# A change to a kernel

A Trainium2 kernel in raw Bass. Each change is traced through the code before it is run; then its result is given, and at the end why.

## The inputs

From the reference program:

~~~python
D_MODEL = 1024
BATCH = 1
SEQ = 512
DEPTH = 2
GRID_W = 64
CTX_LEN = 256
N_MIXERS = 4
N_PER_TYPE = tuple(len(range(m, DEPTH, N_MIXERS)) for m in range(N_MIXERS))
NORM_EPS = 1e-6
CHUNK = 64
HG_DK = 128
HG_HEADS = D_MODEL // HG_DK
HG_DV = D_MODEL // HG_HEADS
HG_WIDTH = HG_HEADS * HG_DK
AT_HD = 64
AT_HEADS = D_MODEL // AT_HD
AT_KV_HEADS = AT_HEADS // 4
AT_GROUP = AT_HEADS // AT_KV_HEADS
AT_Q_DIM = AT_HEADS * AT_HD
AT_KV_DIM = AT_KV_HEADS * AT_HD
AT_QKV_DIM = AT_Q_DIM + 2 * AT_KV_DIM
AT_WINDOW = 128
AT_BLOCK = 128
ROPE_BASE = 10000.0
AXIS_DIM = AT_HD // 2
RT_DK = 256
RT_HEADS = D_MODEL // RT_DK
RT_DV = 2 * RT_DK
RT_QK_DIM = RT_HEADS * RT_DK
RT_V_DIM = RT_HEADS * RT_DV
RT_IN_DIM = 2 * RT_QK_DIM + 2 * RT_V_DIM
RW_HEAD = 64
RW_HEADS = D_MODEL // RW_HEAD
RW_DECAY_LORA = max(32, int(round(1.8 * D_MODEL ** 0.5 / 32)) * 32)
RW_AAA_LORA = max(32, int(round(1.8 * D_MODEL ** 0.5 / 32)) * 32)
RW_GN_EPS = 64e-5
D_FF = 2816
F32 = jnp.float32
~~~

The reference program's inputs, by name, type and shape:

~~~text
x: float32 [1, 512, 1024]
c: float32 [1, 1024]
ctx: float32 [1, 256, 1024]
c_ctx: float32 [1024]
ada_w: float32 [2, 1024, 6144]
ada_b: float32 [2, 6144]
norm1_g: float32 [2, 1024]
norm2_g: float32 [2, 1024]
ffn_w_up: float32 [2, 1024, 5632]
ffn_conv_w: float32 [2, 3, 3, 2816]
ffn_conv_b: float32 [2, 2816]
ffn_w_down: float32 [2, 2816, 1024]
hg_w_in: float32 [1, 1024, 5120]
hg_lb_logits: float32 [3, 1024]
hg_norm_g: float32 [1, 128]
hg_w_out: float32 [1, 1024, 1024]
at_w_qkv: float32 [1, 1024, 1536]
at_b_qkv: float32 [1, 1536]
at_sink: float32 [1, 16]
at_w_out: float32 [1, 1024, 1024]
rt_w_in: float32 [0, 1024, 6144]
rt_decay_exp: float32 [0, 2, 4]
rt_w_out: float32 [0, 2048, 1024]
rw_mix: float32 [0, 6, 1024]
rw_w_rkv: float32 [0, 3, 1024, 1024]
rw_w0: float32 [0, 2, 1024]
rw_w1: float32 [0, 2, 1024, 64]
rw_w2: float32 [0, 2, 64, 1024]
rw_a0: float32 [0, 2, 1024]
rw_a1: float32 [0, 2, 1024, 64]
rw_a2: float32 [0, 2, 64, 1024]
rw_g1: float32 [0, 1024, 160]
rw_g2: float32 [0, 160, 1024]
rw_k_k: float32 [0, 1024]
rw_k_a: float32 [0, 1024]
rw_r_k: float32 [0, 16, 64]
rw_ln_w: float32 [0, 1024]
rw_ln_b: float32 [0, 1024]
rw_w_out: float32 [0, 1024, 1024]
final_norm_g: float32 [1024]
~~~

## The kernel

This version passes the check below. Parts that the changes do not touch are left out, as marked.

~~~python
from contextlib import ExitStack
import concourse.bass as bass
from concourse import mybir
F32 = mybir.dt.float32
F32R = mybir.dt.float32r
BF16 = mybir.dt.bfloat16
U8 = mybir.dt.uint8
ALU = mybir.AluOpType
ACT = mybir.ActivationFunctionType
AX = mybir.AxisListType
P = 128
D = 1024
KC = D // P
CTX, LAT = 256, 512
TOK = CTX + LAT
NCH = TOK // P
CCH = CTX // P
FF = 2816
FC = FF // P
GROUPS = (8, 8, 6)
HEADS = 8
GRID_H, GRID_W = LAT // 64, 64
EPS = 1e-6
LEVELS = 7
AT_SCALE = 64 ** -0.5
FWD = list(range(NCH))
BWD = list(range(CCH - 1, -1, -1)) + list(range(NCH - 1, CCH - 1, -1))
# ... lines 28 to 30 left out
HG_HALVES = [(slice(HG0, 512), slice(0, 384)), (slice(512, HG1), slice(384, TOK))]
T_HG, T_HGO = 0, 5 * HEADS
T_FF0 = T_HGO + KC
FF_TILES = 2 * FC + len(GROUPS) * KC
T_AT = T_FF0 + FF_TILES
T_ATO = T_AT + 12
T_FF1 = T_ATO + KC
TILES = T_FF1 + FF_TILES
ADA_GROUPS = 24
ADA_FIRST = 4
NB = 3
AHEAD = 2
SH1, SC1, G1, SH2, SC2, G2 = range(6)
SMALL = {}
# ... lines 45 to 49 left out
NSMALL = _at
class Tally:
    def __init__(self, base=0):
        self.n = base
    def add(self, n=1):
        self.n += n
        return self
    def now(self, back=0):
        return self.n - back
    def some(self, back=0):
        return self.n - back > 0
    def times(self, m, plus):
        return m * self.n + plus
    def half(self, back=0, unit=1):
        return unit * ((self.n - back + 1) // 2)
def trunk(nc, small_in, x_in, ada_in, w_in, ident_in, masks_in, rope_in, rot_in, tri_in, out):
    ctx = ExitStack()
    with ctx:
        def sb(name, shape, dt=F32, scope=ctx):
            return scope.enter_context(nc.sbuf_tensor(name, shape, dt))
        def sem(name):
            return ctx.enter_context(nc.semaphore(name))
        X = sb("X", [P, KC, TOK])
        HH = sb("HH", [P, KC, TOK], F32R)
        HL = sb("HL", [P, KC, TOK], F32R)
        Y = sb("Y", [P, KC, TOK])
        with ExitStack() as s:
            WR = [sb(f"WR{i}", [P, KC, P], F32, s) for i in range(NB)]
        WL = [sb(f"WL{i}", [P, KC, P], F32R) for i in range(NB)]
        WH = [sb(f"WH{i}", [P, KC, P], F32R) for i in range(NB)]
        AR = [sb(f"ada_raw{i}", [P, 2, 512]) for i in range(4)]
        ident = sb("ident", [P, P])
        ones = sb("ones", [P, 1])
        eps_t = sb("eps_t", [P, 1])
        masks = sb("masks", [P, LEVELS + 1, P], U8)
        small = sb("small", [P, NSMALL])
        sig_c = sb("sig_c", [P, KC, 2])
        silu_w = sb("silu_w", [P, KC, 32])
# ... lines 88 to 96 left out
        def part(name):
            a, b = SMALL[name]
            return small[:, a:b]
        c_in = part("c").rearrange("p (k v) -> p k v", v=2)
        ada_b = part("ada_b")
# ... lines 102 to 109 left out
        with ExitStack() as s:
            FD = [sb(f"FD{i}", [P, 2, TOK], F32, s) for i in range(2)]
            KK = [sb(f"KK{i}", [P, 2, TOK], F32, s) for i in range(2)]
            QQ = [sb(f"QQ{i}", [P, 2, TOK], F32, s) for i in range(2)]
            Q = sb("Q", [P, TOK], F32, s)
            VT = sb("VT", [P, TOK], F32, s)
            V = sb("V", [P, TOK], F32, s)
            RF = sb("RF", [P, TOK], F32, s)
            RB = sb("RB", [P, TOK], F32, s)
            PS = sb("PS", [P, TOK], F32, s)
            SF = sb("SF", [P, NCH - 1, P], F32, s)
            SB = sb("SB", [P, NCH - 1, P], F32, s)
            KL = [sb(f"KL{i}", [P, TOK], F32, s) for i in range(2)]
        with ExitStack() as s:
            GH = sb("GH", [P, max(GROUPS), TOK], F32R, s)
            GL = sb("GL", [P, max(GROUPS), TOK], F32R, s)
            UW = (GRID_H + 2) * (GRID_W + 2)
            UP = [sb(f"UP{i}", [P, UW + CTX + 2], F32, s) for i in range(2)]
            ACC = [sb(f"ACC{i}", [P, TOK], F32, s) for i in range(2)]
            row2 = sb("row2", [P, 512], F32, s)
        with ExitStack() as s:
            KH = sb("KH", [P, TOK], F32R, s)
            KO = sb("KO", [P, TOK], F32R, s)
            QH = sb("QH", [P, 4, LAT], F32R, s)
            QO = sb("QO", [P, 4, LAT], F32R, s)
            AVT = sb("AVT", [P, TOK], F32, s)
            AV = sb("AV", [P, NCH, P], F32, s)
            RAW = [sb(f"RAW{i}", [P, LAT], F32, s) for i in range(2)]
            ROT = sb("ROT", [P, LAT], F32, s)
            PB = [sb(f"PB{i}", [P, 5 * P], F32, s) for i in range(3)]
            PT = [sb(f"PT{i}", [P, 5, 4, P], F32, s) for i in range(2)]
# ... lines 141 to 149 left out
        SLOT = [ctx.enter_context(nc.psum_tensor(f"slot{i}", [P, 1024], F32)) for i in range(2)]
        MA = ctx.enter_context(nc.psum_tensor("MA", [P, 1024], F32))
        MB = ctx.enter_context(nc.psum_tensor("MB", [P, 1024], F32))
        LAT_SLOTS = [t[:, a:a + LAT] for t in (SLOT[0], SLOT[1], MA) for a in (0, 512)]
        NS = len(LAT_SLOTS)
        mask_stage = Y[:, 6:8, :].rearrange("p c t -> p (c t)")[:, 0:(LEVELS + 1) * P]
        SQ = [Y[:, 0, :], Y[:, 1, :]]
        SSQ = Y[:, 2, :]
        NT = [Y[:, 3, :], Y[:, 4, :]]
# ... lines 159 to 165 left out
        tile_done = sem("tile_done")
# ... lines 167 to 193 left out
        BACK, FORE = 0, 1
        def ada_row(n):
            return row0 if n < ADA_FIRST else RB if n < ADA_FIRST + HEADS else row2
        def of_level(t, at, tokens, s):
            whole = t[:, :, :]
            return bass.AP(whole.tensor, whole.offset + at, [list(whole.ap[0]), [2 * s, tokens // (2 * s)], [TOK + s, 2], [1, s]])
        def half(t, plane, s, which):
            return t[:, plane, :].rearrange("p (n two s) -> p n two s", two=2, s=s)[:, :, which, :]
        def total(t, plane, s, which):
            return half(t, plane, s, which)[:, :, 0:1]
        def spread_totals(t, plane, s, which):
            return total(t, plane, s, which).to_broadcast([P, TOK // (2 * s), s])
        def padded(u):
            return u[:, 0:UW].rearrange("p (h w) -> p h w", w=GRID_W + 2), u[:, UW:]
        def window(bi):
            first = max(bi - 1, 0)
            return first, min(bi + 1, LAT // P - 1) - first + 1
        UNITS = [(bi, half, r) for bi in range(LAT // P) for half in range(2) for r in range(4)]
        def spans(layer_tokens):
            lat = (slice(PL0, PE0), slice(CTX, TOK), 0)
            return [(slice(PC0, PL0), slice(0, CTX), 1), lat] if layer_tokens == TOK else [lat]
# ... lines 215 to 231 left out
        PIECES = pieces_after()
        block = ctx.enter_context(nc.Block())
        @block.sync
        def _(sp):
            sp.dma_start(small[:, :], small_in).then_inc(small_in_done, 16)
            sp.dma_start(ident[:, :], ident_in).then_inc(ident_in_done, 16)
            sp.dma_start(X[:, :, :], x_in).then_inc(x_in_done, 16)
            for i in range(4):
                sp.dma_start(AR[i][:, :, :], ada_in[i].rearrange("p (f o) -> p f o", f=2)).then_inc(ada0_in[0], 16)
            for g in range(1, ADA_FIRST):
                sp.dma_start(AD0[:, 4 * g - 4:4 * g, :, :], ada_in[4 * g:4 * g + 4].rearrange("n p (f o) -> p n f o", f=2)).then_inc(ada0_in[g], 16)
            sp.dma_start(mask_stage, masks_in).then_inc(masks_in_done, 16)
            n = 4 * ADA_FIRST
            def load_piece(n):
                i = n - 4 * ADA_FIRST
                if i >= 4:
                    sp.wait_ge(pair_used, i // 2 - 1)
                sp.dma_start(AR[i % 4][:, :, :], ada_in[n].rearrange("p (f o) -> p f o", f=2)).then_inc(piece_in[i % 4], 16)
            for t in range(TILES):
                if t >= NB:
                    sp.wait_ge(tile_done, t - NB + 1)
                sp.dma_start(WR[t % NB][:, :, :], w_in[t]).then_inc(w_in_done[t % NB], 16)
                for _ in range(PIECES.get(t, 0)):
                    load_piece(n)
                    n += 1
                if t == T_AT + 1:
                    for s in range(2):
                        sp.wait_ge(evacuated[s], T_AT // 2)
                    sp.dma_start(rope[:, :, :], rope_in).then_inc(rope_done, 16)
                    sp.dma_start(rotm[:, :], rot_in).then_inc(rope_done, 16)
                    sp.dma_start(tri[:, :, :], tri_in).then_inc(rope_done, 16)
            for c in range(KC):
                sp.wait_ge(out_scaled, c + 1)
                sp.dma_start(out[:, c, :], Y[:, c, CTX:TOK]).then_inc(out_sent, 16)
            sp.wait_ge(out_sent, 16 * KC)
        @block.gpsimd
        def _(pool):
            def split_heads():
                pool.wait_ge(tile_done, T_HGO)
                for h in range(HEADS - 1):
                    pool.wait_ge(y_ready, h + 1)
                    pool.tensor_scalar(HH[:, h, :], Y[:, h, :], 1.0, 0.0, ALU.mult, ALU.add).then_inc(early_hi, 1)
                    pool.wait_ge(early_hi, h + 1)
                    pool.tensor_tensor(HL[:, h, :], Y[:, h, :], HH[:, h, :].bitcast(F32), ALU.subtract).then_inc(early_lo, 1)
            split_heads()
        @block.tensor
        def _(pe):
            mm = nc.tensor.matmul
            turn = nc.tensor.transpose
            tile, rows, pieces, stats, sums, parts = Tally(), Tally(), Tally(), Tally(), Tally(), Tally()
            def chunk(c):
                return slice(PC0 + c * P, PC0 + (c + 1) * P)
            def begin_tile(s):
                assert tile.now() % 2 == s
                tile.add()
                pe.wait_ge(w_split, tile.now())
                if tile.some(2):
                    pe.wait_ge(evacuated[s], tile.half(2))
            def products(s, half, k, hi, lo, kn=KC, hg=False):
                po, to = HG_HALVES[half] if hg else spans(TOK)[half][:2]
                w = tile.now(1) if (tile.now(1)) % 2 == s else tile.now(2)
                mm(SLOT[s][:, po], WH[w % NB][:, k, :], hi[:, k, to], start=(k == 0), stop=False)
                mm(SLOT[s][:, po], WH[w % NB][:, k, :], lo[:, k, to], start=False, stop=False)
                last = mm(SLOT[s][:, po], WL[w % NB][:, k, :], hi[:, k, to], start=False, stop=(k == kn - 1))
                if half == 1 and k == kn - 1:
                    last.then_inc(tile_done, 1)
            def half_tile(s, half, hi, lo, kn=KC, hg=False):
                for k in range(kn):
                    products(s, half, k, hi, lo, kn, hg)
            def first_tiles(tokens, tokens1=None, hg=False):
                for s in range(2):
                    begin_tile(s)
                done = parts.now()
                parts.add(KC)
                for k in range(KC):
                    pe.wait_ge(lo_ready, done + k + 1)
                    for s in range(2):
                        for half in range(2) if (tokens, tokens1 or tokens)[s] == TOK else (1,):
                            products(s, half, k, HH, HL, hg=hg)
            def full_tile(s, tokens, hi, lo, kn=KC, hg=False):
                begin_tile(s)
                if tokens == TOK:
                    half_tile(s, 0, hi, lo, kn, hg)
                half_tile(s, 1, hi, lo, kn, hg)
            def third_tile(tokens, hg=False):
                begin_tile(0)
                for k in range(KC):
                    for half in range(2) if tokens == TOK else (1,):
                        products(0, half, k, HH, HL, hg=hg)
            def more_tiles(pairs, tokens, hi, lo, kn=KC):
                for _ in range(pairs):
                    full_tile(0, tokens, hi, lo, kn)
                    full_tile(1, tokens, hi, lo, kn)
            def ada_turn():
                pe.wait_ge(ada_copied, rows.now())
                if rows.some(1):
                    pe.wait_ge(ada_ready, rows.now(1))
                for m in range(4):
                    last = mm(MB[:, 512 + 2 * m:514 + 2 * m], ada_row(rows.now(1))[:, m * P:(m + 1) * P], fold[:, :], start=True, stop=True)
                last.then_inc(ada_turned, 1)
            def ada_products(src, k):
                for f in range(4):
                    c = 2 * k + f
                    last = mm(MB[32 * f:32 * f + 32, 0:512], silu_w[:, c, :], src(f), start=(k == 0), stop=(k == 2))
                return last
            def ada_pair(k):
                i = pieces.now()
                pieces.add(2)
                for j in range(i, i + 2):
                    pe.wait_ge(piece_in[j % 4], 16 * (j // 4 + 1))
                ada_products(lambda f: AR[(i + f // 2) % 4][:, f % 2, :], k).then_inc(pair_used, 1)
                if k == 2:
                    rows.add()
            def ada_tiles(trips, tokens, hi, lo, kn=KC):
                for _ in range(trips):
                    for j in range(4):
                        begin_tile(j % 2)
                        half_tile(j % 2, 0, hi, lo, kn)
                        if j % 2:
                            ada_pair(j - 1)
                        half_tile(j % 2, 1, hi, lo, kn)
                    ada_turn()
            def token_sums(src, first, dst=MA):
                stats.add()
                for c in range(first, NCH):
                    last = mm(dst[:, c:c + 1], src[:, c * P:(c + 1) * P], ones[:, :], start=True, stop=True)
                last.then_inc(ss_ready, 1)
            def spread(first):
                pe.wait_ge(rstd_ready, stats.now())
                for c in range(first, NCH):
                    last = mm(MB[:, chunk(c)], rstd6[:, c:c + 1].to_broadcast([P, P]), ident[:, :], start=True, stop=True)
                last.then_inc(rstd_spread, 1)
            def norm_pe(first):
                sums.add(KC - 1)
                pe.wait_ge(sq_added, sums.now())
                pe.wait_ge(ada_ready, rows.now())
                token_sums(SSQ, first)
                spread(first)
            pe.wait_ge(silu_ready, 1)
            for g in range(ADA_FIRST):
                pe.wait_ge(ada0_in[g], 16 if g else 64)
                for k in (0, 2):
                    if g == 0:
                        last = ada_products(lambda f: AR[k + f // 2][:, f % 2, :], k)
                    else:
                        last = ada_products(lambda f: AD0[:, 4 * g - 4 + k + f // 2, f % 2, :], k)
                last.then_inc(ada0_used, 1)
                rows.add()
                if g == 0:
                    pe.wait_ge(fold_ready, 1)
                ada_turn()
                if g == ADA_FIRST - 2:
                    sums.add(KC - 1)
                    pe.wait_ge(sq_added, sums.now())
                    token_sums(SSQ, 0)
            pe.wait_ge(ada_ready, rows.now())
            spread(0)
            level, head, scored, mixed = Tally(), Tally(), Tally(), Tally()
            def level_scores(b, n):
                if n != 0:
                    level.add()
                    pe.wait_ge(level_ready, level.now())
                if n >= 0:
                    mixed.add()
                    pe.wait_ge(keys_mixed, mixed.now())
                if scored.some(0):
                    pe.wait_ge(scores_read, scored.now())
                scored.add()
                for c in range(NCH):
                    t = slice(c * P, (c + 1) * P)
                    if n < 0:
                        last = mm(MA[:, chunk(c)], KL[1][:, t], Q[:, t], start=True, stop=True)
                    else:
                        last = mm(MA[:, chunk(c)], KL[n % 2][:, t], of_level(QQ[b], c * P, P, 2 ** n), start=True, stop=True)
                last.then_inc(scores_done, 1)
            def value_turn(b):
                for c in range(NCH):
                    last = turn(MB[:, chunk(c)], VT[:, c * P:(c + 1) * P], ident[:, :])
                last.then_inc(v_turned, 1)
            def key_value(b):
                pe.wait_ge(kq_final, head.now())
                pe.wait_ge(ada_ready, rows.now())
                pe.wait_ge(v_ready, head.now())
                for plane, dst in ((0, MB), (1, MA)):
                    if dst is MA:
                        pe.wait_ge(scores_read, scored.now())
                    for c in range(NCH):
                        last = turn(dst[:, chunk(c)], KK[b][:, plane, c * P:(c + 1) * P], ident[:, :])
                    last.then_inc(k_turned, 1)
                for n, (kt, dst, order) in enumerate(((RF, MB, FWD), (RB, MA, BWD))):
                    pe.wait_ge(kt_ready, head.times(2, n - 1))
                    for c in order[:-1]:
                        t = slice(c * P, (c + 1) * P)
                        last = mm(dst[:, chunk(c)], kt[:, t], V[:, t], start=True, stop=True)
                    last.then_inc(kv_done, 1)
            def outputs(b):
                pe.wait_ge(states_ready, head.times(2, 0))
                for c in range(NCH):
                    t = slice(c * P, (c + 1) * P)
                    f, k = FWD.index(c), BWD.index(c)
                    last = mm(MB[:, chunk(c)], V[:, t], PS[:, t], start=True, stop=(f == 0 and k == 0))
                    if f > 0:
                        last = mm(MB[:, chunk(c)], SF[:, f - 1, :], QQ[b][:, FORE, t], start=False, stop=(k == 0))
                    if k > 0:
                        last = mm(MB[:, chunk(c)], SB[:, k - 1, :], QQ[b][:, BACK, t], start=False, stop=True)
                last.then_inc(o_done, 1)
            def head_sums():
                pe.wait_ge(o_squared, head.now())
                pe.wait_ge(o_evac, head.now())
                token_sums(RF, 0, MB)
            def head_spread():
                spread(0)
            def head_step(b, parity, tail=True, project=True):
                def between(n):
                    if tail and n == 0:
# ... lines 447 to 470 left out
                for n in range(10):
                    if project:
                        s = (parity + n // 2) % 2
                        if n % 2 == 0:
                            begin_tile(s)
                        half_tile(s, n % 2, HH, HL, hg=True)
                    elif 2 <= n < HEADS + 1:
                        pe.wait_ge(early_lo, n - 1)
                        head_products(n - 2)
                    between(n)
            def head_products(k):
                for s in range(2):
                    for half in range(2):
                        products(s, half, k, HH, HL)
            first_tiles(TOK, hg=True)
            third_tile(TOK, hg=True)
            for j in range(3, 5):
                full_tile(j % 2, TOK, HH, HL, hg=True)
            head_step(0, 1, tail=False)
            for _ in range(3):
                head_step(1, 0)
# ... lines 492 to 494 left out
            for s in range(2):
                begin_tile(s)
            head_step(1, 0, project=False)
            key_value(1)
            outputs(1)
# ... lines 500 to 506 left out
            def feed_forward():
                gated.add(2)
                for g, n in enumerate(GROUPS):
# ... lines 510 to 525 left out
                    else:
                        more_tiles(KC // 2 - 1, TOK, GH, GL, n)
            norm_pe(0)
            feed_forward()
            norm_pe(0)
            rot, unit, block_n, vals = Tally(2), Tally(), Tally(), Tally(HEADS)
            def rotate(b, s, back=0):
                pe.wait_ge(evacuated[s], tile.half(back))
                rot.add()
                pe.wait_ge(roped, rot.now(1))
                mm(MA[:, 0:LAT], rotm[:, :], RAW[b][:, :], start=True, stop=True).then_inc(rot_done, 1)
            def at_score(u, bi, half, r):
                hp = slice(64 * half, 64 * half + 64)
                S = (MB, MA)[u % 2]
                first, n = window(bi)
                if u >= 2:
                    pe.wait_ge(probs_ready, unit.times(1, (u - 1)))
                q = slice(bi * P, (bi + 1) * P)
                parts_of = [(QH, KH), (QH, KO), (QO, KH)]
                for e, (a, b) in enumerate(parts_of):
                    mm(S[:, PC0:PL0], a[hp, r, q], b[hp, 0:CTX], start=(e == 0), stop=(e == 2))
                edges = ([(0, 0)] if bi > 0 else []) + ([(n - 1, 1)] if bi < LAT // P - 1 else [])
                for e, (a, b) in enumerate(parts_of):
                    mm(S[:, PL0:PL0 + n * P], a[hp, r, q], b[hp, CTX + first * P:CTX + (first + n) * P], start=(e == 0), stop=False)
                for e, (at, which) in enumerate(edges):
                    last = mm(S[:, PL0 + at * P:PL0 + (at + 1) * P], tri[:, 2, :], tri[:, which, :], start=False, stop=(e == len(edges) - 1))
                last.then_inc(at_scores, 1)
            def at_turn(u, bi, half, r):
                pe.wait_ge(probs_scaled, unit.times(1, (u + 1)))
                if u >= 1:
                    pe.wait_ge(pt_ready, unit.times(1, u))
                for c in range(2 + window(bi)[1]):
                    last = turn(SLOT[0][:, chunk(c)], PB[u % 3][:, c * P:(c + 1) * P], ident[:, :])
                last.then_inc(p_turned, 1)
            def at_values(v, bi, half):
                first, n = window(bi)
                pe.wait_ge(pt_ready, unit.times(1, (4 * v + 4)))
                if half == 0 and bi > 0:
                    pe.wait_ge(at_out, block_n.times(1, bi))
                for j, c in enumerate([0, 1] + [CCH + first + j for j in range(n)]):
                    last = mm(SLOT[1][64 * half:64 * half + 64, 0:512], AV[:, c, 64 * half:64 * half + 64],
                              PT[v % 2][:, j, :, :].rearrange("p r q -> p (r q)"), start=(j == 0), stop=(j == n + 1))
                last.then_inc(pv_done, 1)
            def two_key_heads(i):
# ... lines 570 to 587 left out
                for c in range(NCH):
                    last = turn(SLOT[0][:, chunk(c)], AVT[:, c * P:(c + 1) * P], ident[:, :])
                last.then_inc(v_turned, 1)
                at_score(2, *UNITS[2])
# ... lines 592 to 607 left out
            more_tiles(KC // 2 - 1, LAT, HH, HL)
            norm_pe(CCH)
            lat = Tally()
            def lat_begin():
                tile.add()
                pe.wait_ge(w_split, tile.now())
                f = lat.now()
                lat.add()
                if f >= NS:
                    pe.wait_ge(slot_free[f % NS], f // NS)
                return f, tile.now(1)
            def lat_products(opened, k, kn, hi, lo):
                f, w = opened
                dst, t = LAT_SLOTS[f % NS], slice(CTX, TOK)
                mm(dst, WH[w % NB][:, k, :], hi[:, k, t], start=(k == 0), stop=False)
                mm(dst, WH[w % NB][:, k, :], lo[:, k, t], start=False, stop=False)
                last = mm(dst, WL[w % NB][:, k, :], hi[:, k, t], start=False, stop=(k == kn - 1))
                if k == kn - 1:
                    last.then_inc(tile_done, 1)
            def lat_feed_forward():
                gated.add(2)
                for g, n in enumerate(GROUPS):
                    if g == 0:
                        both = [lat_begin() for _ in range(2)]
                        done = parts.now()
                        parts.add(KC)
                        for k in range(KC):
                            pe.wait_ge(lo_ready, done + k + 1)
                            for opened in both:
                                lat_products(opened, k, KC, HH, HL)
                    for _ in range(2 * n - 2 * (g == 0)):
                        opened = lat_begin()
                        for k in range(KC):
                            lat_products(opened, k, KC, HH, HL)
                    gated.add(n)
                    both = [lat_begin() for _ in range(2)]
                    for opened in both:
                        for k in range(n - 1):
                            pe.wait_ge(g_lo, gated.now(n - 1 - k))
                            lat_products(opened, k, n, GH, GL)
                    pe.wait_ge(g_lo, gated.now())
                    for opened in both:
                        lat_products(opened, n - 1, n, GH, GL)
                    for _ in range(KC - 2):
                        opened = lat_begin()
                        for k in range(n):
                            lat_products(opened, k, n, GH, GL)
            lat_feed_forward()
            norm_pe(CCH)
        @block.scalar
        def _(act):
            go = nc.scalar.activation
            tile, squares, norms, stats = Tally(), Tally(), Tally(), Tally()
            his, added = Tally(), Tally()
            high = Tally()
            def split_high(last):
                while high.now() <= min(last, TILES - 1):
                    t = high.now()
                    act.wait_ge(w_in_done[t % NB], 16 * (t // NB + 1))
                    go(WH[t % NB][:, :, :], WR[t % NB][:, :, :], ACT.Copy).then_inc(w_hi_done, 1)
                    high.add()
            def next_tile():
                split_high(tile.now() + AHEAD)
                tile.add()
                act.wait_ge(tile_done, tile.now())
            act.wait_ge(small_in_done, 16)
            go(sig_c[:, :, :], c_in, ACT.Sigmoid).then_inc(sig_ready, 1)
            act.wait_ge(lb_shifted, 1)
            go(lbt[:, 0:3, :], lbt[:, 0:3, :], ACT.Exp).then_inc(sig_ready, 1)
            def skip_tiles(n):
                split_high(tile.now() + n - 1 + AHEAD)
                tile.add(n)
            def token_std(scale, first, src=MA):
                stats.add()
                act.wait_ge(ss_ready, stats.now())
                go(std6[:, first:NCH], src[:, first:NCH], ACT.Sqrt, bias=eps_t[:, :], scale=scale).then_inc(std_ready, 1)
            def square(c, t):
                if c >= 2:
                    act.wait_ge(sq_added, added.now() + max(1, c - 2))
                go(SQ[c % 2][:, t], X[:, c, t], ACT.Square).then_inc(sq_ready, 1)
            def norm_act(tokens, shift, tiles=None, early=False, ring=None):
                t = slice(TOK - tokens, TOK)
                for c in range(KC if tiles is not None else 0):
                    if tiles is not None:
                        split_high(tiles + c + AHEAD)
                        if ring is None:
                            act.wait_ge(evacuated[c % 2], tiles // 2 + c // 2 + 1)
                        else:
                            act.wait_ge(slot_free[(ring + c) % NS], (ring + c) // NS + 1)
                    square(c, t)
                split_high(tile.now() + AHEAD)
                if not early:
                    added.add(KC - 1)
                    token_std(1.0 / D, (TOK - tokens) // P)
# ... lines 702 to 709 left out
            def ada_copy():
                rows.add()
                act.wait_ge(pair_used, rows.times(2, -2 * ADA_FIRST))
                go(ada_row(rows.now(1))[:, 0:512], MB[:, 0:512], ACT.Copy).then_inc(ada_copied, 1)
            rows = Tally(ADA_FIRST)
            def mixer_hi(tokens, first=0):
                t = slice(TOK - tokens, TOK)
                for c in range(first, KC):
                    go(HH[:, c, t], Y[:, c, t], ACT.Copy).then_inc(hi_ready, 1)
            head = Tally()
            def decays(b, plane, s):
                next_tile()
                go(FD[b][:, plane, :], SLOT[s][:, HG0:HG1], ACT.Sigmoid)
                go(KK[b][:, 1 - plane, :], SLOT[s][:, HG0:HG1], ACT.Sigmoid, scale=-1.0).then_inc(evacuated[s], 1)
            def query(s, h):
                next_tile()
                go(Q[:, :], SLOT[s][:, HG0:HG1], ACT.Copy, scale=oml[:, h:h + 1]).then_inc(evacuated[s], 1)
            mixes, scores = Tally(), Tally()
            def mix_keys(b, n):
                s = 2 ** n
                mixes.add()
                if n:
                    act.wait_ge(keys_ready, mixes.now(1))
                if n or scores.some():
                    act.wait_ge(scores_done, scores.times(LEVELS + 1, n))
                for plane in range(2):
                    k = KL[n % 2][:, :].rearrange("p (n two s) -> p n two s", two=2, s=s)[:, :, plane, :]
                    last = go(k, half(KK[b], plane, s, plane), ACT.Copy)
                last.then_inc(keys_mixed, 1)
            def values(s):
                next_tile()
                go(VT[:, :], SLOT[s][:, HG0:HG1], ACT.Copy).then_inc(evacuated[s], 1)
            def gate(s, h):
                next_tile()
                go(Y[:, h, :], SLOT[s][:, HG0:HG1], ACT.Sigmoid).then_inc(gate_sig, 1)
            def value_copy(b):
                act.wait_ge(v_turned, head.now())
                go(V[:, :], MB[:, PC0:PE0], ACT.Copy).then_inc(v_ready, 1)
            def key_copies():
                for n, (dst, src) in enumerate(((RF, MB), (RB, MA))):
                    act.wait_ge(k_turned, head.times(2, n - 1))
                    go(dst[:, :], src[:, PC0:PE0], ACT.Copy).then_inc(kt_ready, 1)
            def output_copies():
                act.wait_ge(o_done, head.now())
                go(RF[:, :], MB[:, PC0:PE0], ACT.Square).then_inc(o_squared, 1)
                go(V[:, :], MB[:, PC0:PE0], ACT.Copy, scale=hgn).then_inc(o_evac, 1)
            def head_step(b, parity, h, tail=True, project=True):
                s = parity
                mix_keys(b, 0)
# ... lines 759 to 796 left out
            split_high(1)
            norm_act(TOK, SH1 * KC, early=True)
            decays(0, FORE, 0)
            decays(0, BACK, 1)
            query(0, 0)
            values(1)
            gate(0, 0)
            head_step(0, 1, 0, tail=False)
            for i in range(3):
                head_step(1, 0, i * 2 + 1)
                head_step(0, 1, i * 2 + 2)
            head_step(1, 0, 7, project=False)
            key_copies()
            output_copies()
# ... lines 811 to 846 left out
            def lat_feed_forward():
                freed.add(2)
                lat = Tally()
                def spread_out(b):
                    split_high(tile.now() + AHEAD)
                    tile.add()
                    act.wait_ge(tile_done, tile.now())
                    act.wait_ge(g_lo, freed.now(1))
                    freed.add()
                    conv_n.add()
                    act.wait_ge(taps_ready, conv_n.now())
                    f = lat.now()
                    u = LAT_SLOTS[f % NS]
                    grid, _ = padded(UP[b])
                    go(grid[:, 1:1 + GRID_H, 1:1 + GRID_W], u.rearrange("p (h w) -> p h w", w=GRID_W), ACT.Copy)
                    go(ACC[b][:, CTX:TOK], u, ACT.Identity, scale=cw[b][:, 4:5], bias=cw[b][:, 9:10]).then_inc(slot_free[f % NS], 1)
                    lat.add(2)
                    tile.add()
                def gate_chunk(i, b, back):
                    f = lat.now(1 + 2 * back)
                    act.wait_ge(conv_done, conv_n.now(back))
                    go(ACC[b][:, CTX:TOK], ACC[b][:, CTX:TOK], ACT.Gelu).then_inc(gelu_done, 1)
                    act.wait_ge(slot_free[f % NS], f // NS + 1)
                    go(GH[:, i, CTX:TOK], ACC[b][:, CTX:TOK], ACT.Copy).then_inc(g_hi, 1)
                for g, n in enumerate(GROUPS):
                    for i in range(n):
                        spread_out(i % 2)
                        if i > 0:
                            gate_chunk(i - 1, (i - 1) % 2, 1)
                        split_high(tile.now() - 1 + AHEAD)
                    gate_chunk(n - 1, (n - 1) % 2, 0)
                    lat.add(KC)
                    if g < len(GROUPS) - 1:
                        skip_tiles(KC)
                    else:
                        tile.add(KC)
# ... lines 883 to 887 left out
            def at_exp(u, i, half, r):
                hd = slice(i * 8 + half * 4 + r, i * 8 + half * 4 + r + 1)
                S = (MB, MA)[u % 2]
                n = 2 + window(UNITS[u][0])[1]
                act.wait_ge(row_max, unit.times(1, (u + 1)))
                if u >= 3:
                    act.wait_ge(p_turned, unit.times(1, (u - 2)))
                go(PB[u % 3][:, 0:n * P], S[:, PC0:PC0 + n * P], ACT.Exp, scale=AT_SCALE, bias=nm[u % 2][:, :], accum_out=den[u % 4][:, :]).then_inc(probs_ready, 1)
                go(es[u % 4][:, :], nsink[:, hd], ACT.Exp, scale=-1.0, bias=nm[u % 2][:, :]).then_inc(sink_ready, 1)
            def at_copy(u):
                bi, half, r = UNITS[u]
                n = 2 + window(bi)[1]
                v = u // 4
                act.wait_ge(p_turned, unit.times(1, (u + 1)))
                if v >= 2 and r == 0:
                    act.wait_ge(pv_done, pair.times(1, (v - 1)))
                go(PT[v % 2][:, 0:n, r, :], SLOT[0][:, PC0:PC0 + n * P].rearrange("p (n q) -> p n q", q=P), ACT.Copy).then_inc(pt_ready, 1)
            def two_key_heads(i):
                def raw(b, s, j):
                    act.wait_ge(roped, rot.now(1))
                    rot.add()
                    go(RAW[b][:, :], SLOT[s][:, PL0:PE0], ACT.Identity, bias=bqkv[:, i * 6 + j:i * 6 + j + 1]).then_inc(evacuated[s], 1)
# ... lines 910 to 940 left out
        def _(dve):
# ... lines 942 to 945 left out
            def split_low(last):
                while low.now() <= min(last, TILES - 1):
                    t = low.now()
                    dve.wait_ge(w_hi_done, t + 1)
                    tt(WL[t % NB][:, :, :], WR[t % NB][:, :, :], WH[t % NB][:, :, :].bitcast(F32), ALU.subtract).then_inc(w_split, 1)
                    low.add()
            def mark(ins):
                steps.add()
                ins.then_inc(dve_step, 1)
            def settle():
                dve.wait_ge(dve_step, steps.now())
            def link(ins):
                mark(ins)
                settle()
# ... lines 960 to 978 left out
            def ada_add(j):
                dve.wait_ge(ada_turned, rows.now())
                tt(ada[:, j:j + 4, :], MB[:, 512:520].rearrange("p (m v) -> p m v", v=2),
                   ada_b[:, j:j + 4].unsqueeze(2).to_broadcast([P, 4, 2]), ALU.add).then_inc(ada_ready, 1)
            def add_square(c, tokens):
                t = slice(TOK - tokens, TOK)
                if c == 0:
                    return
                dve.wait_ge(sq_ready, squares.now() + c + 1)
                if c > 1:
                    dve.wait_ge(sq_added, added.now())
                added.add()
                tt(SSQ[:, t], SQ[0][:, t] if c == 1 else SSQ[:, t], SQ[c % 2][:, t], ALU.add).then_inc(sq_added, 1)
            def token_rstd(first):
                stats.add()
                dve.wait_ge(std_ready, stats.now())
                nc.vector.reciprocal(rstd6[:, first:NCH], std6[:, first:NCH]).then_inc(rstd_ready, 1)
            dve.wait_ge(ident_in_done, 16)
            link(tt(fold[:, :], ident[:, 0:2], ident[:, 32:34], ALU.add))
            link(tt(fold[:, :], fold[:, :], ident[:, 64:66], ALU.add))
            tt(fold[:, :], fold[:, :], ident[:, 96:98], ALU.add).then_inc(fold_ready, 1)
            for c in range(KC):
                add_square(c, TOK)
            for g in range(ADA_FIRST):
                rows.add()
                ada_add(4 * g)
                if g == ADA_FIRST - 2:
                    token_rstd(0)
            def norm_dve(tokens, gain, scale, shift, early=False):
                t = slice(TOK - tokens, TOK)
                squares.add(KC)
# ... lines 1010 to 1022 left out
                def scaled(c):
                    if c >= 2:
                        dve.wait_ge(lo_ready, lows + c - 1)
                    for po, to, v in spans(tokens):
                        last = stt(NT[c % 2][:, to], X[:, c, to], coef[:, c, v:v + 1], MB[:, po], ALU.mult, ALU.mult)
                    last.then_inc(normed, 1)
                def low(c):
                    his.add()
                    dve.wait_ge(hi_ready, his.now())
                    for _, to, v in spans(tokens):
                        last = stt(HL[:, c, to], NT[c % 2][:, to], ada[:, shift + c, v:v + 1], HH[:, c, to].bitcast(F32), ALU.add, ALU.subtract)
                    last.then_inc(lo_ready, 1)
# ... lines 1035 to 1037 left out
                for c in range(KC):
                    if c + 1 < KC:
                        scaled(c + 1)
                    low(c)
            def mixer_lo(tokens, first=0):
                t = slice(TOK - tokens, TOK)
                for c in range(first, KC):
                    his.add()
                    dve.wait_ge(hi_ready, his.now())
                    tt(HL[:, c, t], Y[:, c, t], HH[:, c, t].bitcast(F32), ALU.subtract).then_inc(lo_ready, 1)
            def residual(tokens, gate):
                for c in range(KC):
                    split_low(tile.now() + AHEAD)
                    tile.add()
                    dve.wait_ge(tile_done, tile.now())
                    for po, to, v in spans(tokens):
                        last = stt(X[:, c, to], SLOT[c % 2][:, po], ada[:, gate + c, v:v + 1], X[:, c, to], ALU.mult, ALU.add)
                    last.then_inc(evacuated[c % 2], 1)
            def last_residual(tokens, gate):
                for c in range(KC):
                    split_low(tile.now() + AHEAD)
                    tile.add()
                    dve.wait_ge(tile_done, tile.now())
                    for po, to, v in spans(tokens):
                        last = stt(X[:, c, to], SLOT[c % 2][:, po], ada[:, gate + c, v:v + 1], X[:, c, to], ALU.mult, ALU.add)
                    last.then_inc(evacuated[c % 2], 1)
                    if c > 0:
                        add_square(c - 1, tokens)
                add_square(KC - 1, tokens)
            head, level = Tally(), Tally()
            def forget(b, parity, h):
                tile.add(2)
                dve.wait_ge(evacuated[parity], tile.half())
                tile.add()
                dve.wait_ge(evacuated[1 - parity], tile.half())
                tile.add(2)
                f = FD[b][:, :, :].rearrange("p d t -> p (d t)")
                link(ts(f, f, oml[:, h:h + 1], lbv[:, h:h + 1], ALU.mult, ALU.add))
            def decayed_queries(b):
                mark(tt(QQ[b][:, :, :], Q[:, :].unsqueeze(1).to_broadcast([P, 2, TOK]), FD[b][:, :, :], ALU.mult))
            def diagonal(b):
                level.add()
                tt(KL[1][:, :], KK[b][:, 0, :], KK[b][:, 1, :], ALU.add).then_inc(level_ready, 1)
            def merge_keys(b, n):
                s = 2 ** n
                settle()
                mixed.add()
                dve.wait_ge(keys_mixed, mixed.now())
                k, f = KK[b], FD[b]
                tt(half(k, 0, s, 0), half(k, 0, s, 0), spread_totals(f, FORE, s, 1), ALU.mult)
                last = tt(half(k, 1, s, 1), half(k, 1, s, 1), spread_totals(f, BACK, s, 0), ALU.mult)
                last.then_inc(keys_ready, 1)
            mixed = Tally()
            def merge_queries(b, n, done):
                s = 2 ** n
                dve.wait_ge(scores_done, done)
                q, f = QQ[b], FD[b]
                tt(half(q, FORE, s, 1), half(q, FORE, s, 1), spread_totals(f, FORE, s, 0), ALU.mult)
                last = tt(half(q, BACK, s, 0), half(q, BACK, s, 0), spread_totals(f, BACK, s, 1), ALU.mult)
                if n < LEVELS - 1:
                    level.add()
                    last.then_inc(level_ready, 1)
                else:
                    last.then_inc(kq_final, 1)
            def merge_totals(b, n):
                if n < LEVELS - 1:
                    dve.wait_ge(level_ready, level.now())
                else:
                    dve.wait_ge(kq_final, head.now())
                s = 2 ** n
                for plane in (FORE, BACK):
                    mark(tt(total(FD[b], plane, s, 0), total(FD[b], plane, s, 0), total(FD[b], plane, s, 1), ALU.mult))
            taken = Tally()
            def take(n):
                taken.add()
                dve.wait_ge(scores_done, taken.now())
                if taken.some(1):
                    dve.wait_ge(scores_read, taken.now(1))
                for c in range(2):
                    t = slice(c * TOK // 2, (c + 1) * TOK // 2)
                    last = nc.vector.copy_predicated(
                        PS[:, t].rearrange("p (c t) -> p c t", t=P), masks[:, n:n + 1, :].to_broadcast([P, NCH // 2, P]),
                        MA[:, PC0 + t.start:PC0 + t.stop].rearrange("p (c t) -> p c t", t=P))
                last.then_inc(scores_read, 1)
            def states(b):
                settle()
                for n, (st, plane, src, order) in enumerate(((SF, FORE, MB, FWD), (SB, BACK, MA, BWD))):
                    dve.wait_ge(kv_done, head.times(2, n - 1))
                    for j, c in enumerate(order[:-1]):
# ... lines 1127 to 1134 left out
            def head_out(h):
                dve.wait_ge(rstd_spread, stats.now())
                link(tt(V[:, :], V[:, :], MB[:, PC0:PE0], ALU.mult))
                y = Y[:, h:h + 1, :].rearrange("p o t -> p (o t)")
                tt(y, y, V[:, :], ALU.mult).then_inc(y_ready, 1)
            def gate(s, h):
                dve.wait_ge(gate_sig, gates.add().now())
                y = Y[:, h:h + 1, :].rearrange("p o t -> p (o t)")
                tt(y, y, SLOT[s][:, HG0:HG1], ALU.mult).then_inc(evacuated[s], 1)
            gates = Tally()
            def head_step(b, parity, h, j0, tail=True, project=True):
                forget(b, parity, h)
                first = tile.now()
                decayed_queries(b)
                if project:
                    split_low(first + 2)
                if tail:
                    states(1 - b)
# ... lines 1153 to 1157 left out
                for n in range(LEVELS):
# ... lines 1159 to 1164 left out
                    if project and n in (0, 2, 3, 4):
                        split_low(first + (3 if n == 0 else n + 2))
                rows.add()
                ada_add(j0)
                if project:
                    gate(parity, h + 1)
            norm_dve(TOK, norm_g[0][:, 0, :], SC1 * KC, SH1 * KC, early=True)
            dve.wait_ge(masks_in_done, 16)
            mark(cp(masks[:, :, :].rearrange("p n t -> p (n t)"), mask_stage))
# ... lines 1174 to 1176 left out
            j0 = 4 * ADA_FIRST
            head_step(0, 1, 0, j0, tail=False)
            for i in range(3):
                head_step(1, 0, i * 2 + 1, i * 8 + (j0 + 4))
                head_step(0, 1, i * 2 + 2, i * 8 + (j0 + 8))
            head_step(1, 0, 7, j0 + 28, project=False)
            states(1)
            token_rstd(0)
# ... lines 1185 to 1189 left out
            def feed_forward(tokens):
# ... lines 1191 to 1229 left out
                for g, n in enumerate(GROUPS):
                    peel = int(g == 0)
                    if peel:
                        body(0, False)
                    for i in range(peel, n // 2):
                        body(i, True, 4 * group + 4 * (i - peel))
                    group += n // 2 - peel
                    n0 += n
# ... lines 1238 to 1242 left out
            def lat_feed_forward():
                lat = Tally()
                for b in range(2):
                    nc.vector.memset(UP[b][:, :], 0.0).then_inc(g_lo, 1)
                def gate_mult(b, back):
                    f = lat.now(1 + 2 * back)
                    dve.wait_ge(gelu_done, conv_n.now(back))
                    dve.wait_ge(tile_done, tile.now(2 * back))
                    tt(ACC[b][:, CTX:TOK], ACC[b][:, CTX:TOK], LAT_SLOTS[f % NS], ALU.mult).then_inc(slot_free[f % NS], 1)
                def gate_low(i, b, back):
                    dve.wait_ge(g_hi, conv_n.now(back))
                    tt(GL[:, i, CTX:TOK], ACC[b][:, CTX:TOK], GH[:, i, CTX:TOK].bitcast(F32), ALU.subtract).then_inc(g_lo, 1)
                def convolve(n, i, n0):
                    b = i % 2
                    split_low(tile.now() + AHEAD)
                    f = lat.now()
                    lat.add(2)
                    tile.add(2)
                    dve.wait_ge(slot_free[f % NS], f // NS + 1)
                    conv_n.add()
                    grid, _ = padded(UP[b])
                    acc = ACC[b][:, CTX:TOK].rearrange("p (h w) -> p h w", w=GRID_W)
                    taps = [k for k in range(9) if k != 4]
                    dve.wait_ge(taps_ready, conv_n.now())
                    for j, k in enumerate(taps):
                        if i > 0 and j == 2:
                            gate_mult(1 - b, 1)
                        if j == 2:
                            cp(cw[1 - b][:, :], conv[:, n0 + i + 1, :]).then_inc(taps_ready, 1)
                        if i > 0 and j == 5:
                            gate_low(i - 1, 1 - b, 1)
                        if j == 6:
                            split_low(tile.now() - 1 + AHEAD)
                        dy, dx = k // 3, k % 3
                        ins = stt(acc, grid[:, dy:dy + GRID_H, dx:dx + GRID_W], cw[b][:, k:k + 1], acc, ALU.mult, ALU.add)
                        if j < len(taps) - 1:
                            link(ins)
                        else:
                            ins.then_inc(conv_done, 1)
                def lat_residual(last):
                    for c in range(KC):
                        split_low(tile.now() + AHEAD)
                        tile.add()
                        f = lat.now()
                        lat.add()
                        dve.wait_ge(tile_done, tile.now())
                        stt(X[:, c, CTX:TOK], LAT_SLOTS[f % NS], ada[:, 48 + G2 * KC + c, 0:1], X[:, c, CTX:TOK],
                            ALU.mult, ALU.add).then_inc(slot_free[f % NS], 1)
                        if last and c > 0:
                            add_square(c - 1, LAT)
                    if last:
                        add_square(KC - 1, LAT)
                n0 = FC
                for g, n in enumerate(GROUPS):
                    for i in range(n):
                        convolve(n, i, n0)
                    gate_mult((n - 1) % 2, 0)
                    gate_low(n - 1, (n - 1) % 2, 0)
                    n0 += n
                    lat_residual(g == len(GROUPS) - 1)
# ... lines 1303 to 1308 left out
            def rope_one(hi, lo, b):
                rot.add()
                dve.wait_ge(rot_done, rot.now())
                mark(tt(RAW[b][:, :], RAW[b][:, :], rope[:, 0, :], ALU.mult))
                mark(tt(ROT[:, :], MA[:, 0:LAT], rope[:, 1, :], ALU.mult))
                settle()
                link(tt(RAW[b][:, :], RAW[b][:, :], ROT[:, :], ALU.add))
                link(cp(hi, RAW[b][:, :]))
                tt(lo, RAW[b][:, :], hi.bitcast(F32), ALU.subtract).then_inc(roped, 1)
            def softmax(u, i):
                if u < len(UNITS):
# ... lines 1320 to 1322 left out
                    dve.wait_ge(at_scores, unit.times(1, (u + 1)))
                    mark(nc.vector.tensor_reduce(mx[u % 2][:, :], (MB, MA)[u % 2][:, PC0:PC0 + n * P], AX.X, ALU.max))
                w = u - 2
                if w >= 0:
# ... lines 1327 to 1336 left out
            def at_evac(bi, i):
                dve.wait_ge(pv_done, pair.now() + 2 * (bi + 1))
                cp(Y[:, i * 4:i * 4 + 4, CTX + bi * P:CTX + (bi + 1) * P], SLOT[1][:, 0:512].rearrange("p (r q) -> p r q", q=P)).then_inc(at_out, 1)
            def two_key_heads(i):
                first = tile.now()
                rope_one(KH[:, CTX:TOK], KO[:, CTX:TOK], 0)
                link(cp(KH[:, 0:CTX], AVT[:, 0:CTX]))
                mark(tt(KO[:, 0:CTX], AVT[:, 0:CTX], KH[:, 0:CTX].bitcast(F32), ALU.subtract))
                split_low(first + 3)
                for r in range(4):
                    rope_one(QH[:, r, :], QO[:, r, :], (r + 1) % 2)
                    split_low(first + min(r + 4, 7))
                for u in range(len(UNITS) + 2):
                    softmax(u, i)
# ... lines 1351 to 1364 left out
def kernel(**inputs):
# ... lines 1366 to 1371 left out
    def cols(v):
        return np.ascontiguousarray(v.reshape(-1, P).T)
    def tiles(w):
        k, n = w.shape
        if k < D:
            w = np.concatenate([w, np.zeros((D - k, n), w.dtype)])
        return w.reshape(KC, P, n // P, P).transpose(2, 1, 0, 3)
# ... lines 1379 to 1389 left out
    def feed(layer):
        up, down = a["ffn_w_up"][layer], a["ffn_w_down"][layer]
        u, v = tiles(up[:, :FF]), tiles(up[:, FF:])
        out, at = [], 0
        for n in GROUPS:
            for c in range(at, at + n):
                out += [u[c:c + 1], v[c:c + 1]]
            out.append(tiles(down[at * P:(at + n) * P]))
            at += n
        return out
# ... lines 1400 to 1415 left out
    }
    small = np.concatenate([packed[n].astype(f, copy=False) for n in SMALL], axis=1)
    assert small.shape[1] == NSMALL
    i = np.arange(P)
    masks = np.zeros((P, LEVELS + 1, P), f)
# ... lines 1421 to 1427 left out
    rope = np.stack([np.tile(np.cos(ang).T, (2, 1)), np.tile(np.sin(ang).T, (2, 1))], axis=1).astype(f)
# ... lines 1429 to 1436 left out
    arrays = {
        "small": small, "x": x, "ada": ada, "w": w, "ident": np.eye(P, dtype=f), "masks": masks.reshape(P, -1),
        "rope": rope, "rot": rot, "tri": tri,
    }
    arrays = {k: np.ascontiguousarray(v) for k, v in arrays.items()}
    nc = bacc.Bacc("TRN2", target_bir_lowering=False, num_devices=1)
    aps = [nc.dram_tensor(f"in_{n}", v.shape, mybir.dt.from_np(v.dtype), kind="ExternalInput").ap() for n, v in arrays.items()]
    out = nc.dram_tensor("out", (P, KC, LAT), F32, kind="ExternalOutput").ap()
# ... lines 1445 to 1449 left out
~~~

## The check

Each version is built for the chip and then run in the instruction-level simulator with its race detector on. The run must end, and the outputs must be finite and agree with the reference within bounds. A version can fail by a data race, a semaphore race, a deadlock, NaN or inf, wrong values, a read of memory that it has not written, or a refusal by the build. The simulator fills memory that was never written with NaN and refuses most reads of bytes that still belong to an earlier tile.

## Change 1, to the kernel above

~~~diff
--- before.py
+++ after.py
@@ -361,12 +361,21 @@
                 for c in range(first, NCH):
                     last = mm(MB[:, chunk(c)], rstd6[:, c:c + 1].to_broadcast([P, P]), ident[:, :], start=True, stop=True)
                 last.then_inc(rstd_spread, 1)
-            def norm_pe(first):
+            def keep_busy(n):
+                for _ in range(n):
+                    mm(MA[:, 512:1024], ident[:, :], small[:, 0:512], start=True, stop=True)
+            def norm_pe(first, more=True):
                 sums.add(KC - 1)
+                if more:
+                    keep_busy(3)
                 pe.wait_ge(sq_added, sums.now())
                 pe.wait_ge(ada_ready, rows.now())
                 token_sums(SSQ, first)
+                if more:
+                    keep_busy(2)
                 spread(first)
+                if more:
+                    keep_busy(4)
             pe.wait_ge(silu_ready, 1)
             for g in range(ADA_FIRST):
                 pe.wait_ge(ada0_in[g], 16 if g else 64)
@@ -653,7 +662,7 @@
                         for k in range(n):
                             lat_products(opened, k, n, GH, GL)
             lat_feed_forward()
-            norm_pe(CCH)
+            norm_pe(CCH, more=False)
         @block.scalar
         def _(act):
             go = nc.scalar.activation
~~~

### Trace

1. The diff, in order.
   - A new PE helper `keep_busy(n)` issues n matmuls into `MA[:, 512:1024]`, stationary `ident[:, :]`, moving `small[:, 0:512]`, each `start=True, stop=True`, with no wait and no increment.
   - `norm_pe` gains `more=True`. It adds 3 such matmuls before `pe.wait_ge(sq_added, ...)`, 2 between `token_sums(SSQ, first)` and `spread(first)`, and 4 after `spread`.
   - The last call becomes `norm_pe(CCH, more=False)`, which is the old sequence.

2. Legality of one added matmul. `MA` is `[P, 1024]` F32, so columns 512 to 1023 are bytes 2048 to 4095 of the tensor: exactly its second bank. The output is 512 fp32 columns, the Trainium skill's per-matmul limit on its PSUM page. Stationary is 128x128 F32, moving is 128x512 F32, and both are in SBUF with K = 128. Existing code already mixes F32 `ident` with F32 operands in `spread`. No type or shape fault appears.

3. Is `small` at least 512 columns wide? The `SMALL` entries are left out, but uses bound it. `c` is `(k v)` with v=2 and k=KC=8: 16 columns. `ada_b` is added to `ada`, whose index reaches 48 + 5*8 + 7 = 95: 96 columns. `conv` serves n0 from FC=22 for 22 more chunks, and `cw` is indexed up to 9, so about 44*10 = 440 columns if it is a part of `small`. The sum is 552, before gains, biases and sinks. The range fits on that reading.

4. Who writes `small[:, 0:512]`? The first DMA on sync writes the whole tensor and increments `small_in_done`. ACT waits on it before reading `c_in`, which feeds `sig_ready` and then the silu weights. PE starts with `pe.wait_ge(silu_ready, 1)`, which depends on those values. The load is therefore ordered before every `keep_busy`. `lbt` is exponentiated in place early; if it lies in `small`, its results feed `oml` and the decays, and these precede the HG tiles that PE waits on. No printed line writes a view of `small` late. The omitted preparation lines do not allow a stronger statement. `ident` is already read by PE in `turn`.

5. Bank use inside `norm_pe`. `token_sums` writes `MA[:, c:c+1]` for c in first..5, all in the first bank. ACT reads `src[:, first:NCH]` there after `ss_ready`. The 2 matmuls issued meanwhile write the second bank, so PE and ACT are in different banks. The skill's PSUM page sets the collision and the cleared bits per bank, so neither the sums nor the read is disturbed. `spread` writes `MB`, which DVE reads after `rstd_spread`; the 4 trailing matmuls are again in MA's second bank.

6. First call, after the hgrn mixer. Could the 3 early matmuls overwrite something still read, since they precede the `sq_added` wait? The users of MA's second bank are the level scores, key turns and backward key-value products.
   - DVE `take` increments `scores_read` on its last read. `key_value` waits `scores_read` before it turns into MA, at a count covering the last scores.
   - ACT `key_copies` reads MA and increments `kt_ready`. PE waits `kt_ready` before it writes the MA key-value products.
   - DVE `states` reads those. `outputs` waits `states_ready` at `head.times(2, 0)`, which for 8 heads is 16.
   
   The increments in `states` are on left-out lines, but the PE wait for both states precedes the SB matmuls that consume them. Head sums use `MB` through `token_sums(RF, 0, MB)`. After that the output projection uses `SLOT`. MA has no reader left.

7. Second call, after `feed_forward()`. The visible PE products in it go to `SLOT[s]`; the ada work goes to `MB`. The previous norm's ACT read of MA was the first bank and was closed by `rstd_ready`. The body lines are partly left out, yet the printed tile helpers name only `SLOT`. The matmuls after `spread` then precede the attention tiles, `rotate` into `MA[:, 0:LAT]` (first bank), and `at_score`, which writes both banks from PE. Those are later writes by the same engine; the PSUM page states that matmuls complete in program order.

8. Third call, `norm_pe(CCH)` after attention. There are 4*2*4 = 32 units per key-head pair, and odd u uses `MA`. The last is u = 31. DVE reads it for `row_max`, then ACT reads it in Exp and increments `probs_ready`. The scaling follows that, and `at_turn(31)` waits `probs_scaled` for 32 in the first pair and for 64 in the second. For a middle unit of the first pair, u = 17, `at_score(19)` waits `probs_ready` for 18, which covers unit 17. Thus before the projection tiles PE has already seen the last MA reads finish. `keep_busy(3)` is safe here without another wait.

9. The next question is the handover to `lat_feed_forward`. `LAT_SLOTS` index 5 is `MA[:, 512:1024]`, and for f < 6 `lat_begin` does not wait on `slot_free`. At f = 5 its first matmul has `start=True`, so it overwrites the dummy values; the dummy writes are earlier on PE and no other engine reads them. f = 4 is MA's first bank, whose ACT read finished before `rstd_ready`, which `spread` waited on. At f = 11, `slot_free[5]` must reach 1; the new matmuls touch no semaphore, so this count stays as before.

10. Last call. Here the second MA bank could hold a down-projection result that DVE is still folding into `X` in `lat_residual`, while the early dummy matmuls would be unguarded. `more=False` suppresses all three bursts, so the hazard never arises.

11. Semaphores and accumulation. Every existing `last` in `token_sums` and `spread` is still bound to its own matmul; `keep_busy` returns nothing and shares no name. No wait count moves. Each dummy group opens and closes in one instruction, and none falls inside an open accumulation group in that bank, since calls sit between completed tiles. Values written are never consumed. No allocation is added, so there is no space question.

12. Ranking. No certain fault is found. The riskiest access is `keep_busy(3)` before the `sq_added` wait in the third call; `probs_scaled` in `at_turn`, after the Exp read, closes it, with `more=False` guarding the last call. The residual doubt is the omitted feed-forward body, the width of `small`, and a possible late write into it. The forecast is that this version passes.

Verdict before the run: it passes the check (chance of passing: 88 in 100).

### Result

The version passed the check. It also gave the right result on a Trainium2 chip.

## Why change 1 passed

A near version failed with a data race:

~~~text
PsumBankConflict: PSUM bank conflict (core 0): PE WRITE(MA) and the earlier DVE READ(MA) both use PSUM bank 5, partitions 0-31, and nothing orders them: the earlier instruction is DVE instruction #2017 and engine PE is only synchronized with DVE instructions through #2016.
[cut]
~~~

From that version to this one:

~~~diff
--- before.py
+++ after.py
@@ -367,9 +367,11 @@
             def norm_pe(first, more=True):
                 sums.add(KC - 1)
-                keep_busy(3)
+                if more:
+                    keep_busy(3)
                 pe.wait_ge(sq_added, sums.now())
                 pe.wait_ge(ada_ready, rows.now())
                 token_sums(SSQ, first)
-                keep_busy(2)
+                if more:
+                    keep_busy(2)
                 spread(first)
                 if more:
~~~

The easiest place to break is the last `norm_pe`. `lat_feed_forward` uses 2*22 + 3*8 = 68 slots, so the last eight, f = 60 to 67, are the final down-projection. f = 65 gives 65 % 6 = 5, which is `MA[:, 512:1024]`. DVE reads it in the `stt` of `lat_residual`. PE's last `slot_free` wait, at f = 67, covers only f = 61. Nothing printed before `pe.wait_ge(sq_added, sums.now())` makes PE wait for the f = 65 read, so an early `keep_busy(3)` could overwrite that result.

The near version issued it unconditionally. Its message names a PE write and an earlier DVE read of MA in bank 5, with PE ordered only through #2016 and the read at #2017. That #2017 is the f = 65 read is likely; the message names no line. `if more:` with `norm_pe(CCH, more=False)` removes the write. The guarded `keep_busy(2)` stands after the `sq_added` wait, so the first guard is the one that matters.

The other calls have their MA readers finished first: the attention one through `probs_ready` and `probs_scaled`. The rule, from the Trainium skill's PSUM page and the message, is that two engines' accesses to one bank and 32-partition quadrant must be ordered.

The trace in hindsight. The forecast was right. Step 10 decided it: a down-projection result in the second MA bank may still be read by DVE while unguarded dummies write, and `more=False` removes them. It gave no slot number; the slot is f = 65, the sixth of the last eight. Step 3 guessed that `conv` lies in `small`, step 4 left open a late write into it, step 6 rested on the left-out increments in `states`, and step 7 on the partly left-out feed-forward body. The pass settles that these hide no fault on this build, and the chip run gave the right result too. The near version's message confirms the hazard of step 10.

To carry over. When filler matmuls with no wait are added to a helper called at several places, check at each call whether another engine may still be reading the target PSUM bank, and count rotating slots to the last one before the helper's first wait.
